# A change to a kernel

A Trainium2 kernel in raw Bass. Each change is traced through the code before it is run; then its result is given, and at the end why.

## The inputs

From the reference program:

~~~python
D_MODEL = 1024
BATCH = 1
SEQ = 512
DEPTH = 1
HEAD_DIM = 64
GRID_W = 64
NA_HEADS = 8
NA_KH = 8
NA_KW = 16
DIL_CONFIGS = ((128, 1), (512, 4), (2048, 16))
DIL_HEADS_PER_GROUP = 4
DIL_HEADS = DIL_HEADS_PER_GROUP * len(DIL_CONFIGS)
DIL_QBLOCK = 64
ROT_DIM = HEAD_DIM // 4
ROPE_THETA = 500000.0
D_FF = -(-8 * D_MODEL // (3 * 256)) * 256
EPS = 1e-6
NEG_INF = -1e30
WA = NA_HEADS * HEAD_DIM
WB = DIL_HEADS * HEAD_DIM
WB_OUT = DIL_HEADS_PER_GROUP * HEAD_DIM
W_IN = 3 * WA + 3 * WB + 2 * D_MODEL
f32 = jnp.float32
DEPTH_2 = 2
CTX_LEN = 256
N_MIXERS = 2
NORM_EPS = 1e-6
ATTN_HEADS = 16
ATTN_KV_HEADS = 4
HEAD_DIM_2 = D_MODEL // ATTN_HEADS
ATTN_GROUP = ATTN_HEADS // ATTN_KV_HEADS
Q_WIDTH = ATTN_HEADS * HEAD_DIM_2
KV_WIDTH = ATTN_KV_HEADS * HEAD_DIM_2
QKV_WIDTH = Q_WIDTH + 2 * KV_WIDTH
AXIS_DIM = HEAD_DIM_2 // 2
ROPE_THETA_2 = 10000.0
Q_BLOCK = 128
HGRN_WIDTH = D_MODEL
HGRN_EXPAND = 128
HGRN_HEADS = HGRN_WIDTH // HGRN_EXPAND
HGRN_DK = HGRN_EXPAND
def setup_inputs(seed=0):
    out = dict(first_inputs(seed))
    for name, value in second_inputs(seed + 1).items():
        if name != "x":
            out[name + "_2"] = value
    return out
def setup_inputs(seed=0):
    import zlib
    import numpy as np
    out = dict(_drawn_inputs(seed))
    spreads = {}
    factors = {'b_ada': 3.108,
     'g_norm1': 8.0,
     'g_norm2': 3.509,
     'b_gate': 8.0,
     'g_qa': 8.0,
     'g_ka': 8.0,
     'g_qb': 8.0,
     'g_kb': 8.0,
     'rpb': 8.0,
     'ctx_2': 4.189,
     'norm_mix_w_2': 3.746,
     'norm_ffn_w_2': 2.685,
     'attn_q_norm_2': 8.0,
     'attn_k_norm_2': 8.0,
     'hgrn_out_norm_2': 24.217}
    for name, (base, spread) in spreads.items():
        noise = np.random.default_rng([zlib.crc32(name.encode()), seed]).standard_normal(out[name].shape)
        drawn = base * np.exp(spread * noise) if base else spread * noise
        out[name] = __import__('jax').numpy.asarray(drawn.astype(out[name].dtype))
    for name, factor in factors.items():
        out[name] = (out[name] * factor).astype(out[name].dtype)
    return out
~~~

## The kernel

This version passes the check below. Parts that the changes do not touch are left out, as marked.

~~~python
from collections import namedtuple
from contextlib import ExitStack
import numpy as np
import concourse.bass as bass
from concourse import mybir
F32 = mybir.dt.float32
F32R = mybir.dt.float32r
BF16 = mybir.dt.bfloat16
U8 = mybir.dt.uint8
ALU = mybir.AluOpType
ACT = mybir.ActivationFunctionType
AX = mybir.AxisListType
NT = 512
NC = 256
# ... lines 15 to 82 left out
for _name, _c in (("b1", 48), ("b2", 48), ("b3", 48), ("g1", 8), ("g2", 8),
                  ("bg", 16), ("gqa", 1), ("gka", 1), ("gqb", 1), ("gkb", 1), ("nm0", 8), ("nm1", 8),
# ... lines 85 to 88 left out
def seg(a, n):
    return ((a, n),)
def ktiles(t0, n):
    return tuple(seg(128 * t, 128) for t in range(t0, t0 + n))
def flat(toks):
    for t in toks:
# ... lines 95 to 98 left out
def frozen(x):
    return type(x)(map(frozen, x)) if type(x) in (list, tuple) else x
class Cell:
    def __init__(self, ap, free=()):
        self.ap, self.rdy, self.free, self.busy = ap, [], list(free), False
class Ring:
    def __init__(self, aps, free=()):
# ... lines 106 to 109 left out
    def next(self):
        c = self.cells[self.n % len(self.cells)]
        self.n += 1
        return c
# ... lines 114 to 120 left out
        self.hi, self.lo, self.rdy, self.free = hi, lo, [], list(free)
# ... lines 122 to 125 left out
Silu = namedtuple("Silu", "x t_in t_done")
# ... lines 127 to 133 left out
VCopy = namedtuple("VCopy", "on dst src t_mm t_free t_done")
# ... lines 135 to 142 left out
Gate = namedtuple("Gate", "src out bias t_mm t_free t_done")
GMul = namedtuple("GMul", "sg src t_mm t_sg t_done")
# ... lines 145 to 168 left out
HOutB = namedtuple("HOutB", "o f r sg gain t_in t_nrm t_sg t_mul")
HOutC = namedtuple("HOutC", "f hi lo t_in t_free t_hi t_lo")
Final = namedtuple("Final", "x gain r t_in t_done")
class Waiter:
    def __init__(self, eng, sems):
        self.eng, self.sems, self.seen = eng, sems, {}
    def wait_ge(self, *toks):
        most = {}
        for name, v in flat(toks):
# ... lines 178 to 182 left out
def build_program(nc, t_in, out):
    plan = []
    count, last = {}, {}
    def put(step):
        plan.append(type(step)(*map(frozen, step)))
    def tick(name, n=1):
        count[name] = count.get(name, 0) + n
        last[name[0]] = (name, count[name])
        return (name, count[name])
# ... lines 192 to 194 left out
    def dma(queue, dst, src, *waits, name=None):
        if name is None:
            name = f"d{len(dma_names)}"
        if name not in dma_names:
            dma_names.append(name)
        put(Dma(queue, dst, src, list(waits), name))
        return tick(name, 16)
    base = [16512]
    def place(name, shape, dt, at):
        return nc.alloc_sbuf_tensor_at(name, shape, dt, offset=at)
    def fixed(name, n, dt=F32, size=4):
        at = base[0]
        base[0] += (n * size + 31) // 32 * 32
        return place(name, [128, n], dt, at), at
    XL, _ = fixed("XL", 8 * NT)
    XC, XC_at = fixed("XC", 8 * NC)
# ... lines 211 to 218 left out
    CONST, _ = fixed("CONST", 640)
    COL, _ = fixed("COL", NCOLS)
# ... lines 221 to 223 left out
    COEF, _ = fixed("COEF", 48)
    SMALL, _ = fixed("SMALL", 16)
    ROPE, _ = fixed("ROPE", 1024)
# ... lines 227 to 234 left out
    def take():
        return banks[free_banks.pop(0)]
    def give(b, *tok):
        b.free = list(flat(tok))
        free_banks.append(banks.index(b))
    def claim(on):
        if on:
            for i in range(4):
                banks[i].free = scores.cells[i // 2].free
                free_banks.append(i)
        else:
            for i in range(4):
                free_banks.remove(i)
            for i, c in enumerate(scores.cells):
                c.free = banks[2 * i].free + banks[2 * i + 1].free
    def col(name, k=0):
        return COL[:, COLS[name][0] + k:COLS[name][0] + k + 1]
    units, adas = [], []
    hbm = [0]
    def getunit(src, rows, cols):
        u = Unit()
        u.key = (src, rows, cols)
        u.nk, u.n = len(rows), sum(n for _, n in cols)
        u.k, u.first_at, u.rel, u.rel_at = len(units), len(plan), None, None
        locate(u)
        shape = lambda t: t[:, 0:u.sz].rearrange("p (k n) -> p k n", k=u.nk)
        u.buf = RAW[u.k % NRAW][:, 0:u.sz]
        u.w, u.hi, u.lo = shape(RAW[u.k % NRAW]), shape(SHI[u.k % NSPL]), shape(SLO[u.k % NSPL])
        u.raw, u.tok = f"d_raw{u.k % NRAW}", ("g_lo", u.k + 1)
        u.t_raw = (u.raw, 16 * (u.k // NRAW + 1))
        units.append(u)
        return u
    def locate(u):
        u.sz = u.nk * u.n
        u.off = hbm[0]
        hbm[0] += 128 * u.sz
    def getada(src, m, cell):
# ... lines 272 to 277 left out
        adas.append(u)
        return u
    def release(u, tok):
        u.rel, u.rel_at = tok, len(plan)
    def with_splits(steps):
        at, p = [], 0
        for u in units:
# ... lines 285 to 288 left out
            at.append((p, Split(u, units[u.k - NSPL].rel if u.k >= NSPL else None)))
        done, n = [], 0
        for i, st in enumerate(steps):
            while n < len(at) and at[n][0] <= i:
                done.append(at[n][1])
                n += 1
            done.append(st)
# ... lines 296 to 302 left out
    def arena(specs, free, end=END):
        at, rings = AR, {}
        for name, (n, cols, dt, size) in specs.items():
            aps = []
            for i in range(n):
                aps.append(place(f"{name}_{names[0]}", [128, cols], dt, at)[:, :])
# ... lines 309 to 343 left out
    def main_with(bg, main, every):
        for i, _ in enumerate(main, 1):
            if i % every == 0:
                next(bg, None)
    def bgz(main, every=4):
        i = 0
        for got in main:
# ... lines 351 to 354 left out
            if i % every == 0:
                next(bg, None)
            yield
    def some(bg, n):
        for _ in range(n):
            if next(bg, "end") == "end":
# ... lines 361 to 368 left out
    def slots(cells):
        for i, c in enumerate(cells):
# ... lines 371 to 380 left out
    def ada_tile(layer, m, u, cell):
# ... lines 382 to 384 left out
        put(Ada(u, cs, MODS[layer][:, n * m:n * m + n], col(("b1", "b2", "b3")[layer], m), cdump.ap, t_c, cdump.free))
        if n == 2:
            cdump.free = [(t[0], t[1] - 1)]
        cell.free, cell.at = [t], len(plan)
# ... lines 389 to 399 left out
    def mtok(layer, m):
        while (layer, m) not in mod_tok:
            next(background[0])
        return mod_tok[(layer, m)]
    coef_n = [0]
    def coef(layer, part, g, ctxv=0):
# ... lines 406 to 409 left out
        t_mod = [mtok(layer, 8 * part + k) for k in range(8)]
# ... lines 411 to 413 left out
    def broadcast_c(rows, cells, wait):
        toks = []
        for row, c in zip(rows, cells):
            d = dma("act", c, t_in["k_crow"][row, :].partition_broadcast(128), wait)
            t = tick("a_cs")
            put(Silu(c, d, t))
            toks.append(t)
        return toks
# ... lines 422 to 432 left out
        s.free = [t_add]
        sq.tok = [t_add]
    def rstd(sq):
        a = sq.cell.ap[:, 0:sq.T]
        b = take()
# ... lines 438 to 440 left out
        give(b, t_ln)
        return sq.cell, t_rs
    def norm_tile(k, xs, rdy, T, rs, cf, t_cf, sh, t_sh, W, h, h_free):
        (r, t_r), s = rs, W["f"].next()
        t1, t2 = tick("v_nf"), tick("a_nhi")
        put(NormA(xs[k], cf, r.ap[:, 0:T], s.ap[:, 0:T], T, [t_r, t_cf, rdy[k]], s.free, t1, h[k][0], sh, t_sh, h_free, t2))
        r.free = [t1]
        return k, s.ap[:, 0:T], s, sh, t1, t2
    def norm_low(k, x, s, sh, t1, t2, W, h, h_rdy, h_free):
        t3 = tick("v_nlo")
        put(NormB(x, sh, h[k][0], h[k][1], t1, t2, h_free, t3))
        s.free = [t2, t3]
# ... lines 453 to 462 left out
    def proj(u, c0, parts):
        toks = []
        for o, h, rdy, t_free in parts:
            for k in range(0, u.nk, 2):
                end = k + 2 >= u.nk
                terms = [(u.hi[:, j, c0:c0 + 128], u.lo[:, j, c0:c0 + 128], h[j][0], h[j][1], rdy[j])
                         for j in range(k, min(k + 2, u.nk))]
                work[0] += 3 * sum(h[j][0].shape[1] for j in range(k, min(k + 2, u.nk)))
                t = tick("p_mm") if end else None
                put(Chunk(o, terms, k == 0, end, [u.tok] + (t_free if k == 0 else []), t))
                if not end:
                    yield
            toks.append(t)
        return toks
    def accum(us_of, hid, parts, stats=()):
        m = 0
        while m < 8:
            ua, wide = us_of(128 * m)
            n = sum(u.nk for u in ua)
            for c in range(0, wide, 128):
                t_xs = []
                for c0, T, gate, X, x_rdy in parts:
                    b = take()
# ... lines 486 to 498 left out
                    t_xs.append(t2)
                    give(b, t2)
                if c + 128 == wide:
                    for u in ua:
                        release(u, t)
# ... lines 504 to 532 left out
    def headnorm(sq, bank, src, t_mm, T, gain, W, dst, t_dfree, views=None):
        s, t1 = sq
        b2 = take()
# ... lines 536 to 539 left out
        put(HNorm(s.ap[:, 0:T], b2.ap[:, 0:T], T, r.ap[:, 0:T], src, dst, dview, rview, gain, t1, b2.free, t2,
                  r.free, t3, t4, t_dfree, t5))
        s.free = [t2]
        give(b2, t3)
        r.free = [t5]
        give(bank, t5)
        return t5
    def roped(n, t_n, T, perm, W, dst, t_dfree, t_rope, dview=None, xview=None):
        b3 = take()
# ... lines 549 to 553 left out
        give(b3, t7)
        n.free = [t9]
        r2.free = [t9]
        return t9
    flipv = [0]
    def vproj(src, c0, ntok, lhs, dst, dtok, dfree):
        ua = [getunit(src, ktiles(4 * a, 4), seg(c0, 256)) for a in range(2)]
        for i in range(ntok):
            b = take()
            for a in range(2):
                u = ua[a]
                terms = []
                for k in range(4):
                    h, l, rdy = lhs(i, 4 * a + k)
                    terms.append((h, l, u.hi[:, k, :], u.lo[:, k, :], rdy))
                work[0] += 12 * 256
                t = tick("p_mm") if a else None
                put(Chunk(b.ap[:, 0:256], terms, a == 0, a == 1, [u.tok] + (b.free if a == 0 else []), t))
                if a == 0:
                    yield
            if i == ntok - 1:
                for u in ua:
                    release(u, t)
            flipv[0] ^= 1
            on = "a" if flipv[0] else "v"
            t2 = tick(on + "_vcopy")
            put(VCopy(on, dst(i), b.ap[:, 0:256], t, dfree, t2))
            give(b, t2)
            dtok.append(t2)
            yield
    flip = [0]
    def attention(items, W, finish):
        st, out_of = {}, {}
        def s1(pair):
            mms, t_q, used = [], [], []
            for it in pair:
                mm, t = it["scores"]()
                work[0] += 2 * sum(at.stop - at.start for at, _, _ in mm)
                mms.append(mm)
                t_q += t
                used.append((it["e"](), W["m"].next(), scores.next()))
# ... lines 595 to 600 left out
            for h, (it, (e, m, ps)) in enumerate(zip(pair, used)):
# ... lines 602 to 607 left out
        def s2(it):
            e, t_e = st[id(it)]
            nk = it["n"] // 128
            p = W["pt"].next()
            toks = []
            for j0 in range(0, nk, 3):
                j1 = min(nk, j0 + 3)
                b = take()
# ... lines 616 to 620 left out
                give(b, t2)
                toks.append(t2)
            e.free = [t_mm]
            st[id(it)] = (p, toks)
# ... lines 625 to 630 left out
        def s3(pair):
            ps, toks = zip(*(st.pop(id(it)) for it in pair))
            nk = pair[0]["n"] // 128
            b = take()
            vals = [[it["values"](j) for j in range(nk)] for it in pair]
            work[0] += 512 * nk
            t_mm = tick("p_pv")
            put(Pv([p.ap for p in ps], nk, b.ap[:, 0:128], [[v for v, _ in vs] for vs in vals], list(toks), vals[0][0][1],
                   b.free, t_mm))
            for p in ps:
                p.free = [t_mm]
            return b, t_mm
        pairs = [items[i:i + 2] for i in range(0, len(items), 2)]
        n = len(pairs)
        for i in range(n + 4):
            if 0 <= i - 1 < n:
                for it in pairs[i - 1]:
                    shares(it)
            if 0 <= i - 3 < n:
                out_of[i - 3] = s3(pairs[i - 3])
                yield
            if 0 <= i - 2 < n:
                for it in pairs[i - 2]:
                    s2(it)
                yield
            if i < n:
                for key in pairs[i][0].get("needs", ()):
                    yield from after(key)
                s1(pairs[i])
                if "scored" in pairs[i][1]:
                    emitted.add(pairs[i][1]["scored"])
                yield
            if 0 <= i - 3 < n:
                finish(pairs[i - 3][0], *out_of.pop(i - 3))
                if "done" in pairs[i - 3][1]:
                    emitted.add(pairs[i - 3][1]["done"])
    def out_split(bank, t_mm, src, hi, lo, t_free):
        t1, t2 = tick("a_ohi"), tick("v_olo")
        put(OutSplit(src, hi, lo, t_mm, t_free, t1, t2))
        give(bank, t2)
        return [t1, t2]
    def gates(layer, part, ctxv=0):
        return lambda m: (mod(layer, part, m, ctxv), mtok(layer, 8 * part + m))
    def hids(W):
        return [Hid(a.ap, b.ap, a.free) for a, b in zip(W["hh"].cells, W["hl"].cells)]
    def marked(items, needs, name):
        items[0]["needs"] = needs
        items[-1]["scored"] = name + " scored"
        items[-1]["done"] = name + " done"
        return items
    d_col = dma("sp", COL[:, :], t_in["k_cols"])
    c_at = END - 3 * 4 * USZ
    cb = [place(f"cb{i}", [128, USZ], F32, c_at + 4 * USZ * i)[:, :] for i in range(2)]
    cdump = Cell(place("cdump", [128, USZ], F32, c_at + 8 * USZ)[:, :])
    c1 = place("c1", [128, USZ], F32, XC_at)[:, :]
    cbc = {0: ([c1], broadcast_c([0], [c1], []))}
    d_const = dma("act", CONST[:, :], t_in["k_const"])
    d_xl = dma("act", XL[:, :].rearrange("p (k n) -> p k n", k=8), t_in["xT"].rearrange("(k p) n -> p k n", p=128))
    xl = [XL[:, NT * k:NT * k + NT] for k in range(8)]
    xc = [XC[:, NC * k:NC * k + NC] for k in range(8)]
    xl_rdy, xc_rdy = [[d_xl] for _ in range(8)], [[] for _ in range(8)]
    hl = [(HLh[:, NT * k:NT * k + NT], HLl[:, NT * k:NT * k + NT]) for k in range(8)]
    hc = [(HCh[:, NC * k:NC * k + NC], HCl[:, NC * k:NC * k + NC]) for k in range(8)]
    hl_rdy, hc_rdy = [[] for _ in range(8)], [[] for _ in range(8)]
    eps, tiny = SMALL[:, 0:1], SMALL[:, 5:6]
    gq8, gqb8, gaq8 = SMALL[:, 2:3], SMALL[:, 3:4], SMALL[:, 4:5]
    t_eps, t_g8 = tick("v_eps", 2), tick("v_g8", 3)
    put(Setup(d_col))
# ... lines 699 to 713 stand in the diff
    first = [m for k in range(8) for m in (k, 8 + k)]
    early = slots([Cell(place(f"early{i}", [128, USZ], F32, AR + 4 * USZ * i)[:, :]) for i in range(12)])
    loads = {m: ada_load(0, m, c) for m, c in zip(first, [None] * 2 + early)}
    st = Stats(NT, W)
    for k in range(8):
        square(st, k, xl[k], [d_xl])
    rs1 = rstd(st)
    vn = W["vb"].cells[0].ap[:, 0:2048].rearrange("p (t n) -> p t n", t=4)
    vn_tok, vn_read = [], []
    v_banks = [take() for _ in range(4)]
    def v_tiles(k):
        if k % 2 == 0:
            v_tiles.unit = getunit("w_in", ktiles(k, 2), seg(1024, 512))
        u, toks = v_tiles.unit, []
        for i, b in enumerate(v_banks):
            t = tick("p_mm") if k == 7 or k % 2 and i == 3 else None
            terms = [(hl[k][0][:, 128 * i:128 * i + 128], hl[k][1][:, 128 * i:128 * i + 128], u.hi[:, k % 2, :],
                      u.lo[:, k % 2, :], hl_rdy[k])]
            put(Chunk(b.ap, terms, k == 0, k == 7, [u.tok] + (b.free if k == 0 else []), t))
            toks.append(t)
        if k % 2:
            release(u, t)
        return toks
    def started():
        o = COEF[:, 0:8]
        late = None
        for k in range(9):
            if k < 8:
                for m in (k, 8 + k):
                    ada_tile(0, m, *(loads[m] if m in loads else ada_load(0, m)))
                t_cf = tick("v_coef")
                put(Coef(o[:, k:k + 1], MOD1[:, 8 + k:9 + k], col("g1", k), [mod_tok[(0, 8 + k)]]))
                now = norm_tile(k, xl, xl_rdy, st.T, rs1, o[:, k:k + 1], t_cf, MOD1[:, k:k + 1], mod_tok[(0, k)], W, hl, [])
            if late:
                norm_low(*late, W, hl, hl_rdy, [])
                toks = v_tiles(k - 1)
            late = now
        return toks
    coef_n[0] = 1
    toks = started()
    t_first = mod_tok[(0, 15)]
    for c in (W["va"].cells + W["qa"].cells + W["vb"].cells + W["qb"].cells + W["e"].cells):
        c.free = [t_first]
    MK = W["mk"].cells[0].ap.bitcast(BF16)
    d_mask = dma("pool", W["mk"].cells[0].ap, t_in["k_mask"], t_first)
    d_rope = dma("pool", ROPE[:, :], t_in["k_rope"][0], t_first)
    for i, (b, t) in enumerate(zip(v_banks, toks)):
        on = "av"[i % 2]
        vn_tok.append(tick(on + "_vcopy"))
        put(VCopy(on, vn[:, i, :], b.ap, t, t_first, vn_tok[-1]))
        give(b, vn_tok[-1])
    va = W["va"].cells[0].ap.rearrange("p (t n) -> p t n", t=4)
    va_tok = []
    vscr = nc.dram_tensor("vscr", [NT, 512], F32, kind="Internal").ap()
    vn_read.append(dma("act", vscr.rearrange("(t p) n -> p t n", p=128), vn, vn_tok))
    for t in range(4):
        src = vscr.rearrange("(r c) n -> c r n", r=8)[16 * t:16 * t + 16, :, :]
        va_tok.append(dma("act", va[:, t, :], src, vn_read, t_first))
    bg = ada(0, range(16, 48))
# ... lines 773 to 780 stand in the diff
        b = take()
        t, = yield from proj(u, 0, [(b.ap, hl, hl_rdy, b.free)])
        release(u, t)
        sq = squared(b.ap, t, NT, W)
# ... lines 785 to 794 stand in the diff
    windows = ((128, 256, 0), (0, 384, 256), (0, 256, 640))
    biases = {}
    def bias_load(n, t_free):
        if n < 24:
            c = W["bi"].next()
            k, h, wide = n % 6 // 2, 2 * (n // 6) + n % 2, windows[n % 6 // 2]
            biases[n] = (c.ap[:, 0:wide[1]], dma("act", c.ap[:, 0:wide[1]],
                                                 t_in["k_bias"][h, :, wide[2]:wide[2] + wide[1]], t_free,
                                                 name=f"d_bias{n % 5}"))
    def bias_done(n, tok):
        W["bi"].cells[n % 5].free = [tok]
        bias_load(n + 5, tok)
    for n in range(5):
        bias_load(n, t_first)
    def na_items(j):
        res = []
        for t in range(4):
            for h in range(2):
                k0, k1 = max(0, t - 1), min(3, t + 1)
                n = 128 * (k1 - k0 + 1)
                it = {"n": n, "t": t, "j": j, "h": h}
                block = 6 * j + 2 * (0, 1, 1, 2)[t] + h
                def scores(t=t, h=h, k0=k0, n=n, it=it, block=block):
                    q, k = qa_cells[("q", j)], qa_cells[("k", j)]
                    it["mask"] = biases[block]
                    p0 = 64 * h
                    return [(slice(0, n), q.ap[p0:p0 + 64, 128 * t:128 * t + 128],
                             k.ap[p0:p0 + 64, 128 * k0:128 * k0 + n])], [q.rdy, k.rdy]
                def scored_by(tok, t=t, h=h):
                    if t == 3 and h == 1:
                        qa_cells[("q", j)].free = [tok]
                        qa_cells[("k", j)].free = [tok]
                it["scores"], it["scored_by"], it["e"] = scores, scored_by, W["e"].next
                if t != 1:
                    it["masked"] = lambda tok, block=block: bias_done(block, tok)
                it["values"] = lambda jj, k0=k0, h=h: (va[:, k0 + jj, 128 * j + 64 * h:128 * j + 64 * h + 64], va_tok)
                res.append(it)
        return res
    def na_make(it, b, t_mm):
        j, t = it["j"], it["t"]
        v = lambda a: a.rearrange("p (r c) -> p c r", r=8)[:, 16 * t:16 * t + 16, :]
        src = b.ap[:, 0:128].rearrange("p (c r) -> p c r", r=8)
# ... lines 837 to 842 stand in the diff
        t, = yield from proj(u, 0, [(b.ap, hl, hl_rdy, b.free)])
# ... lines 844 to 856 stand in the diff
    e2 = Ring([place(f"e2_{i}", [128, 768], F32, e_at - 7680 + 3072 * i + 1536 * (i // 2))[:, :] for i in range(4)])
    def dl_e():
        if e2.n == 0:
            for c in e2.cells[0:2]:
                c.free = [c2.free for c2 in W["bi"].cells]
        if e2.n == 2:
            for c in e2.cells[2:4]:
                c.free = [c2.free for c2 in W["e"].cells]
        return e2.next()
    def dl_items(j):
        res = []
        for r in range(4):
            for h in range(2):
                it = {"n": 768, "r": r, "j": j, "h": h}
                def scores(r=r, h=h):
                    p0 = 64 * h
                    mms, toks = [], []
                    for g in range(3):
                        q, k = qb_cells[("q", g, j)], qb_cells[("k", g, j)]
                        o = (slice(0, 512), slice(512, 640), slice(640, 768))[g]
                        kk = k.ap[p0:p0 + 64, 0:512] if g == 0 else k.ap[p0:p0 + 64, 128 * r:128 * r + 128]
                        mms.append((o, q.ap[p0:p0 + 64, 128 * r:128 * r + 128], kk))
                        toks += [q.rdy, k.rdy]
                    return mms, toks
                def values(jj, r=r, h=h):
                    c = 128 * j + 64 * h
                    g, t = (0, jj) if jj < 4 else (jj - 3, r)
                    return vb[:, g, t, c:c + 64], vb_tok
                it["scores"], it["values"], it["e"] = scores, values, dl_e
                it["scored_by"] = lambda tok: None
                it["mask"] = (mdl[:, r, :], d_mask)
                res.append(it)
        return res
# ... lines 890 to 900 stand in the diff
            qb_cells[(w_, g, 1)] = Cell(qb2[i], na_done)
        return
        yield
    heads = []
    for j in range(4):
        heads += marked(na_items(j), [f"q {j}", f"k {j}"], f"na {j}")
    for j in range(2):
        heads += marked(dl_items(j), [f"dilated {w} {g} {j}" for g in range(3) for w in "qk"], f"dilated {j}")
# ... lines 909 to 920 stand in the diff
    def lat_part(gate):
        return (0, NT, gate, xl, xl_rdy)
    def ctx_part(gate):
        return (NT, NC, gate, xc, xc_rdy)
    def merge(W, hid, stats):
        for p in range(4):
            hs = [hid[(2 * p + q) % len(hid)] for q in range(2)]
            sgs = {}
# ... lines 929 to 942 stand in the diff
                u = getunit(src, ktiles(0, nk), seg(256 * p, 256))
                for q in range(2):
                    b = take()
                    t, = yield from proj(u, 128 * q, [(b.ap, o, ord_, b.free)])
                    if q == 1:
                        release(u, t)
                    sg, t1 = sgs[(q, off)]
                    t2 = tick("v_gmul")
                    put(GMul(sg.ap, b.ap, t, t1, t2))
                    give(b, t2)
                    sgs[(q, off)] = (sg, t2)
                    yield
            for q in range(2):
                (s1, t1), (s2, t2) = sgs[(q, 0)], sgs[(q, 8)]
                h = hs[q]
                t3, t4, t5 = tick("v_gsum"), tick("a_ghi"), tick("v_glo")
                put(GSum(s1.ap, s2.ap, h.hi, h.lo, [t1, t2], t3, h.free, t4, t5))
                s2.free = [t3]
                s1.free = [t4, t5]
                h.rdy = [t4, t5]
            yield
            if p:
                yield from accum(lambda c0, p=p: ([getunit("w_o", ktiles(2 * (p - 1), 2), seg(c0, 512))], 512),
                                 prev, [lat_part(gates(0, 2))])
            prev = hs
        yield from accum(lambda c0: ([getunit("w_o", ktiles(6, 2), seg(c0, 512))], 512),
                         prev, [lat_part(gates(0, 2))], stats)
    def ffn(W, hid, li, srcs, accs, stats):
        done = 0
        groups = [list(range(4 * g, min(4 * g + 4, FT))) for g in range(6)]
        pend = []
        def out_of(g):
            tiles = groups[g]
            def us(c0):
                wide = USZ // len(tiles)
                return [getunit(f"ffo{li}", ktiles(tiles[0], len(tiles)), seg(c0, wide))], wide
            return accum(us, [hid[i % len(hid)] for i in tiles], accs, stats if g == 5 else ())
        for i in range(FT):
            h = hid[i % len(hid)]
            u = getunit(f"ffi{li}", ktiles(0, 8), seg(128 * i, 128))
            bs = [take() for _ in srcs]
            ts_ = yield from proj(u, 0, [(b.ap[:, 0:T], hh, rdy, b.free) for b, (c0, T, hh, rdy) in zip(bs, srcs)])
            release(u, ts_[-1])
            f = W["f"].next()
            tf = []
            for b, t, (c0, T, _, _) in zip(bs, ts_, srcs):
                t1 = tick("a_silu")
                put(SiluF(b.ap[:, 0:T], f.ap[:, c0:c0 + T], t, f.free, t1))
                give(b, t1)
                tf.append(t1)
            yield
            u = getunit(f"ffi{li}", ktiles(0, 8), seg(2816 + 128 * i, 128))
            bs = [take() for _ in srcs]
            ts_ = yield from proj(u, 0, [(b.ap[:, 0:T], hh, rdy, b.free) for b, (c0, T, hh, rdy) in zip(bs, srcs)])
            release(u, ts_[-1])
            rdy_, fr = [], []
            for b, t, t1, (c0, T, _, _) in zip(bs, ts_, tf, srcs):
                t2, t3, t4 = tick("v_up"), tick("a_uhi"), tick("v_ulo")
                put(Up(f.ap[:, c0:c0 + T], b.ap[:, 0:T], h.hi[:, c0:c0 + T], h.lo[:, c0:c0 + T], t, t1, t2,
                               h.free, t3, t4))
                give(b, t2)
                fr += [t3, t4]
            f.free = fr
            h.rdy = fr
# ... lines 1007 to 1009 left out
            if i == groups[done][-1]:
                pend.append(done)
# ... lines 1012 to 1014 left out
    W = arena({"hh": (6, 512, F32R, 4), "hl": (6, 512, F32R, 4), "f": (4, 512, F32, 4), "r": (2, 512, F32, 4)}, blk, c_at)
# ... lines 1016 to 1018 left out
    cdump.free = blk
    bg = chain(ada(1, range(48)), ada(2, range(48)))
    background[0] = bg
    st = Stats(NT, W)
    main_with(bg, merge(W, hid, [st]), 8)
    put(Table("natural_log_exp_and_others"))
    obu = all_now()
    d_xc = dma("act", XC[:, :].rearrange("p (k n) -> p k n", k=8), t_in["ctxT"].rearrange("(k p) n -> p k n", p=128), obu)
    xc_rdy = [[d_xc] for _ in range(8)]
    d_rope2 = dma("act", ROPE[:, :], t_in["k_rope"][1], obu)
    hfree = all_now()
    cf, t_cf = coef(0, 4, "g2")
    norm(xl, xl_rdy, st, cf, t_cf, lambda k: (mod(0, 3, k), mtok(0, 24 + k)), W, hl, hl_rdy, hfree)
    st = Stats(NT, W)
    main_with(bg, ffn(W, hid, 0, [(0, NT, hl, hl_rdy)], [lat_part(gates(0, 5))], [st]), 9)
# ... lines 1034 to 1039 left out
    norm(xl, xl_rdy, st, cf, t_cf, lambda k: (mod(1, 0, k, 0), mtok(1, k)), W, hl, hl_rdy, hfree)
    cf, t_cf = coef(1, 1, "nm0", 1)
    norm(xc, xc_rdy, stc, cf, t_cf, lambda k: (mod(1, 0, k, 1), mtok(1, k)), W, hc, hc_rdy, hfree)
    claim(False)
    blk = all_now()
    W = arena({"f": (4, 512, F32, 4), "r": (2, 512, F32, 4), "hh": (3, TT, F32R, 4), "hl": (3, TT, F32R, 4),
               "q": (2, TT, F32, 4), "k": (2, TT, F32, 4), "v": (1, 6 * 256, F32, 4), "e": (4, TT, F32, 4),
               "pt": (2, TT, F32, 4), "m": (8, 8, F32, 4)}, blk, c_at)
    hid = hids(W)
    cat = [(0, NT, hl, hl_rdy), (NT, NC, hc, hc_rdy)]
    def proj2(u, cat):
        bs = [take() for _ in cat]
        toks = yield from proj(u, 0, [(b.ap[:, 0:T], hh, rdy, b.free) for b, (c0, T, hh, rdy) in zip(bs, cat)])
        release(u, toks[-1])
        return bs, toks
    def qk2(cell, cols, g, name):
        u = getunit("qkv", ktiles(0, 8), cols)
        b1 = take()
        t1, = yield from proj(u, 0, [(b1.ap, hl, hl_rdy, b1.free)])
        s1 = squared(b1.ap, t1, NT, W)
        yield
        b2 = take()
        t2, = yield from proj(u, 0, [(b2.ap[:, 0:NC], hc, hc_rdy, b2.free)])
        release(u, t2)
        s2 = squared(b2.ap[:, 0:NC], t2, NC, W)
        def tail():
            n = W["f"].next()
            t5 = headnorm(s1, b1, b1.ap, t1, NT, g, W, n.ap, n.free)
# ... lines 1068 to 1075 left out
    def lhs_cat(i, k):
        if i < 4:
            return lhs_nat(i, k)
# ... lines 1079 to 1088 left out
    def att_items(i, hslot):
        res = []
        todo = [("l", t, h) for t in range(4) for h in range(2)] + [("c", t, h) for t in range(2) for h in range(2)]
        for kind, t, h in todo:
            c0 = 128 * t + (0 if kind == "l" else NT)
            k0, n = (0, TT) if kind == "l" else (NT, NC)
# ... lines 1095 to 1101 left out
            def scored_by(tok, last=(kind == "c" and t == 1 and h == 1)):
# ... lines 1103 to 1106 left out
            it["values"] = lambda jj, kv=kv, t0=(0 if kind == "l" else 4): (v2[:, t0 + jj, 64 * kv:64 * kv + 64], v2_tok)
            res.append(it)
# ... lines 1109 to 1114 left out
    def out2(i, hs, stats=()):
        top = 8 * (i // 4) + i % 4
        rows = ((64 * top, 64), (64 * (top + 4), 64))
        return accum(lambda c0: ([getunit("awo", (rows,), seg(c0, 512))], 512),
                     [hs], [lat_part(gates(1, 2, 0)), ctx_part(gates(1, 2, 1))], stats)
    run(pipelined([qk2(kcells[0], seg(1024, 128), col("ak"), "k2 0"), qk2(kcells[1], seg(1152, 128), col("ak"), "k2 1"),
                   qtile(0), vproj("qkv", 1280, 6, lhs_cat, lambda i: v2[:, i, :], v2_tok, blk)]))
    heads, dense = [], []
    for i in range(8):
        heads += marked(att_items(i, hid[i % 3]), [f"q2 {i}"] + [f"out2 {i - 3}"] * (i > 2), f"att {i}")
    for i in range(8):
        if i < 7:
            dense += [after(f"att {i - 1} scored")] if i > 0 else []
            dense += [qtile(i + 1)]
        if i > 0:
            dense += [after(f"att {i - 1} done"), out2(i - 1, hid[(i - 1) % 3]), note(f"out2 {i - 1}")]
    weave((attention(heads, W, make2), 1.1), (pipelined(dense), 1.0))
# ... lines 1132 to 1136 left out
    norm(xl, xl_rdy, st, cf, t_cf, lambda k: (mod(1, 3, k, 0), mtok(1, 24 + k)), W, hl, hl_rdy, hfree)
    cf, t_cf = coef(1, 4, "nf0", 1)
    norm(xc, xc_rdy, stc, cf, t_cf, lambda k: (mod(1, 3, k, 1), mtok(1, 24 + k)), W, hc, hc_rdy, hfree)
    W = arena({"hh": (6, TT, F32R, 4), "hl": (6, TT, F32R, 4), "f": (4, TT, F32, 4), "r": (2, 512, F32, 4)}, all_now(), c_at)
    hid = hids(W)
    st, stc = Stats(NT, W), Stats(NC, W)
    main_with(bg, ffn(W, hid, 1, cat, [lat_part(gates(1, 5, 0)), ctx_part(gates(1, 5, 1))], [st, stc]), 6)
# ... lines 1144 to 1146 left out
    norm(xl, xl_rdy, st, cf, t_cf, lambda k: (mod(2, 0, k, 0), mtok(2, k)), W, hl, hl_rdy, hfree)
    cf, t_cf = coef(2, 1, "nm1", 1)
    norm(xc, xc_rdy, stc, cf, t_cf, lambda k: (mod(2, 0, k, 1), mtok(2, k)), W, hc, hc_rdy, hfree)
    blk = all_now()
    W = arena({"v": (1, 6 * 256, F32, 4), "xy": (4, 2 * TT, F32, 4), "kk": (2, TT, F32, 4), "q": (2, NT, F32, 4),
               "sg": (2, NT, F32, 4), "t": (2, TT + 1, F32, 4), "ek": (1, TT, F32, 4), "eq": (1, NT, F32, 4),
               "R": (1, 2 * NT, F32, 4), "A": (1, NT, F32, 4), "kt": (1, TT, F32, 4), "S": (4, 128, F32, 4),
               "f": (1, NT, F32, 4), "r": (1, NT, F32, 4), "hh": (2, NT, F32R, 4), "hl": (2, NT, F32R, 4),
               "hm": (1, 7 * 128, U8, 1), "pe": (4, 8, F32, 4), "de": (4, 8, F32, 4)}, blk)
    hid = hids(W)
    vx = Cell(place("vx", [128, 6 * 256], F32, XC_at)[:, :], blk)
# ... lines 1158 to 1163 left out
    put(HMask(W["hm"].cells[0].ap, c.ap[:, 0:896], dma("act", c.ap[:, 0:896], t_in["k_hmask"], blk), t_hm))
    c.free = [t_hm]
    d_rs = dma("act", RS, t_in["k_reset"], blk)
# ... lines 1167 to 1171 left out
    H = {}
    def parts_of(c):
        return c.ap[:, TT:2 * TT], c.ap[:, 0:TT]
    def hgate(h, d):
        u = getunit("hin", ktiles(0, 8), seg(2048 + 1024 * d + 128 * h, 128))
        if h > 1:
            yield from after(f"levels {h - 2}")
        bs, toks = yield from proj2(u, cat)
# ... lines 1180 to 1184 left out
        for b, t, (c0, T, _, _) in zip(bs, toks, cat):
            t1 = tick("v_zmax")
            put(ZMax(a.ap[:, c0:c0 + T], b.ap[:, 0:T], t, a.free, t1))
            give(b, t1)
            t_z.append(t1)
# ... lines 1190 to 1211 left out
    def hq(h):
        u = getunit("hin", ktiles(0, 8), seg(128 * h, 128))
        if h > 1:
            yield from after(f"levels {h - 2}")
        bs, toks = yield from proj2(u, cat[:1])
        q = W["q"].next()
        t = tick("a_qcopy")
        put(QCopy(q.ap, bs[0].ap, toks[0], q.free, t))
        give(bs[0], t)
# ... lines 1221 to 1224 left out
    def hg(h):
        u = getunit("hin", ktiles(0, 8), seg(1024 + 128 * h, 128))
        if h > 1:
            yield from after(f"head {h - 2}")
        bs, toks = yield from proj2(u, cat[:1])
        s = W["sg"].next()
        t = tick("v_zmax")
        put(ZMax(s.ap, bs[0].ap, toks[0], s.free, t))
        give(bs[0], t)
# ... lines 1234 to 1239 left out
    def hscan(h, O):
# ... lines 1241 to 1258 left out
        def turned(d, ek):
            kt, t_kt = W["kt"].next(), []
            for n0, n1 in ((0, 2), (2, 5)):
                b = take()
# ... lines 1263 to 1265 left out
                give(b, t2)
# ... lines 1267 to 1269 left out
        def read(d, n, S, eq, t_eq):
# ... lines 1271 to 1275 left out
            S.free.append(t)
# ... lines 1277 to 1284 left out
        for d in range(2):
            _, _, pend, dec, t_pd = H[(h, d)]
            S = []
            for n, i in enumerate(order[d]):
                b = take()
# ... lines 1290 to 1295 left out
                if S:
                    old.free.append(t2)
                give(b, t2)
                S.append(S2)
# ... lines 1300 to 1314 left out
    def hlevels(h, At, a_tok):
# ... lines 1316 to 1318 left out
        def left(lv):
# ... lines 1320 to 1326 left out
            for d, c in enumerate(cells):
                at, step = (0, b) if d == 0 else (b, -b)
                D.append(bass.AP(tensor=c.ap.tensor, offset=c.ap.offset + at,
                                 ap=[[2 * TT, 128], [2 * b, n], [TT + step, 2], [1, b]]))
                out.append(bass.AP(tensor=R.ap.tensor, offset=R.ap.offset + at,
# ... lines 1332 to 1334 left out
                piv.append(edge.unsqueeze(2).to_broadcast([128, n, 2, b]))
# ... lines 1336 to 1341 left out
        def right(lv):
            R, t_exp, t_q, on = done[lv]
            b = take()
# ... lines 1345 to 1349 left out
            give(b, t6)
# ... lines 1351 to 1360 left out
    def hhead(h):
# ... lines 1362 to 1371 left out
        kf.free = [kf.rdy, t]
        kb.free = [kb.rdy, t]
# ... lines 1374 to 1377 left out
        b = take()
        work[0] += 2048
        t1, t2 = tick("p_diag"), tick("a_diag")
        put(DiagQ(R.ap[:, 0:NT], q.ap, b.ap, At.ap, [t, q.rdy], b.free, t1, At.free, t2))
        R.free = [t1]
        give(b, t2)
# ... lines 1384 to 1391 left out
        O = take()
# ... lines 1393 to 1404 left out
        def tail():
# ... lines 1406 to 1412 left out
            t1 = tick("a_osq")
            put(HSquare(O.ap, f.ap, t, f.free, t1))
            yield
            yield
            b = take()
            work[0] += 2048
            t2, t3, t4 = tick("p_ostat"), tick("a_oln"), tick("a_ors")
            put(HOutA(f.ap, b.ap, r.ap, t1, b.free, t2, r.free, t3, t4))
            give(b, t3)
# ... lines 1422 to 1426 left out
            sg, hs = H[("g", h)], heads_out[h]
# ... lines 1428 to 1431 left out
            put(HOutB(O.ap, f.ap, r.ap, sg.ap, col("on", h), [t4, t2], t5, sg.rdy, t6))
            r.free = [t5]
            give(O, t5)
            sg.free = [t6]
# ... lines 1436 to 1443 left out
    def hwo(h0, stats=()):
        yield from after(f"head {h0 + 1}")
        yield from accum(lambda c0: ([getunit("hwo", ktiles(h0, 2), seg(c0, 512))], 512),
                         heads_out[h0:h0 + 2], [lat_part(gates(2, 2, 0))], stats)
        emitted.add(f"out of heads {h0}")
    def hv(p):
# ... lines 1450 to 1453 left out
        yield from vproj("hin", 4096 + 256 * p, 6, lhs_cat,
                         lambda i: c.ap.rearrange("p (t n) -> p t n", t=6)[:, i, :], c.rdy, c.free)
        emitted.add(f"v {p} of the mixer")
    spare = [place(f"late{i}", [128, NT], F32R, AR + at)[:, :] for i, at in enumerate((45056, 48160, 30720, 33792))]
    heads_out = [hid[h % 2] for h in range(6)] + [Hid(spare[0], spare[1], []), Hid(spare[2], spare[3], [])]
    dense = []
    for h in range(8):
        dense += [hgate(h, 0), hgate(h, 1), hq(h)]
        dense += [hv(h // 2)] if h % 2 == 0 else []
        dense += [hg(h)] + ([hwo(h - 3)] if h in (3, 5) else [])
    dense += [hwo(4)]
    weave((pipelined([hhead(h) for h in range(8)]), 0.36), (pipelined(dense), 1.0))
    W = {"f": W["R"], "r": W["r"]}
# ... lines 1467 to 1470 left out
    norm(xl, xl_rdy, st, cf, [t_cf, t_lb], lambda k: (mod(2, 3, k, 0), mtok(2, 24 + k)), W, hl, hl_rdy, hfree)
    W = arena({"hh": (6, NT, F32R, 4), "hl": (6, NT, F32R, 4), "f": (4, NT, F32, 4), "r": (2, 512, F32, 4)}, all_now())
# ... lines 1473 to 1478 left out
    for k in range(8):
        t = tick("v_out")
        put(Final(xl[k], col("fn", k), r.ap, [t_r, xl_rdy[k]], t))
        dma("sp", outv[k], xl[k], t)
    steps = with_splits(plan)
    with ExitStack() as ctx:
        S = {}
# ... lines 1486 to 1489 left out
        def _(eng):
# ... lines 1491 to 1494 left out
            for u in load_order():
                sp.wait_ge(u.t_free)
                src = t_in["k_w"][u.off:u.off + 128 * u.sz].rearrange("(p n) -> p n", p=128)
# ... lines 1498 to 1504 left out
        def _(eng):
# ... lines 1506 to 1530 left out
            def vcopy(st):
                if st.on == "a":
                    a.wait_ge(st.t_mm, st.t_free)
                    eng.activation(st.dst, st.src, ACT.Copy).then_inc(S["a_vcopy"], 1)
# ... lines 1535 to 1632 left out
            own = {Dma: dma_, Table: table, Silu: silu_c, Split: split, Square: square_, Rstd: rstd_, NormA: norm_a,
                   VCopy: vcopy, HSq: hsq, HNorm: hnorm, Score: score, Flip: flip_, OutSplit: osplit, Gate: gate,
# ... lines 1635 to 1688 left out
        def _(eng):
            v = Waiter(eng, S)
            def setup(st):
# ... lines 1692 to 1694 left out
                for o, c in ((gq8, "gqa"), (gqb8, "gqb"), (gaq8, "aq")):
                    eng.tensor_scalar(o, col(c), 0.125, None, ALU.mult).then_inc(S["v_g8"], 1)
# ... lines 1697 to 1708 left out
            def ada_(st):
# ... lines 1710 to 1712 left out
                for j, c in enumerate(st.cs):
# ... lines 1714 to 1757 left out
            def gmul(st):
                v.wait_ge(st.t_mm, st.t_sg)
                eng.tensor_tensor(st.sg, st.sg, st.src, ALU.mult).then_inc(S["v_gmul"], 1)
# ... lines 1761 to 1834 left out
            def hout_b(st):
# ... lines 1836 to 1839 left out
                eng.tensor_tensor(st.f, st.f, st.sg, ALU.mult).then_inc(S["v_omul"], 1)
# ... lines 1841 to 1847 left out
            own = {Setup: setup, Square: square_, NormA: norm_a, NormB: norm_b, Ada: ada_, Coef: coef_, VCopy: vcopy, HNorm: hnorm, HRope: hrope, Score: score, Flip: flip_,
# ... lines 1849 to 1855 left out
        def _(eng):
# ... lines 1857 to 1860 left out
            def chunk(st):
                p.wait_ge(st.waits)
                n = len(st.terms)
                for j, (lh, ll, rh, rl, t_h) in enumerate(st.terms):
# ... lines 1865 to 1904 left out
            def scan_t(st):
                p.wait_ge(st.t_in, st.t_bank)
                for j, i in enumerate(st.tiles):
# ... lines 1908 to 1938 left out
def small_columns(x):
# ... lines 1940 to 1942 left out
    parts = {
        "b1": fm(x["b_ada"][0]),
        "b2": fm(x["ada_b_2"][0]), "b3": fm(x["ada_b_2"][1]), "g1": fm(x["g_norm1"][0]), "g2": fm(x["g_norm2"][0]),
        "bg": fm(x["b_gate"][0]), "gqa": h2(x["g_qa"][0]), "gka": h2(x["g_ka"][0]), "gqb": h2(x["g_qb"][0]),
# ... lines 1947 to 1952 left out
def bias_windows(rpb):
# ... lines 1954 to 1959 left out
    for t, a, n in ((0, 128, 256), (1, 0, 384), (3, 0, 256)):
# ... lines 1961 to 1963 left out
        parts.append(np.where(inside, table, np.float32(-1e30))[:, :, a:a + n])
    return np.concatenate(parts, 2)
SOURCES = {
    "ada0": ("w_ada", 0), "ada1": ("ada_w_2", 0), "ada2": ("ada_w_2", 1), "w_in": ("w_in", 0),
# ... lines 1968 to 1972 left out
def pack_weights(x, units):
    w = np.empty(sum(128 * u.sz for u in units), np.float32)
    for u in units:
        name, layer = SOURCES[u.key[0]]
        m = x[name][layer]
        if len(u.key) == 2:
            w[u.off:u.off + 128 * u.sz] = m[:, 128 * u.key[1]:128 * u.key[1] + 128].T.reshape(-1)
# ... lines 1980 to 1986 left out
        w[u.off:u.off + 128 * u.sz] = b.reshape(u.nk, 128, u.n).transpose(1, 0, 2).reshape(-1)
    return w
def build(nc):
# ... lines 1990 to 1992 left out
    t = {n: nc.dram_tensor("in_" + n, s, F32, kind="ExternalInput").ap() for n, s in shapes.items()}
    t["k_w"] = nc.dram_tensor("in_k_w", [TOTAL_W], F32, kind="ExternalInput").ap()
    out = nc.dram_tensor("out_0", [1024, 512], F32, kind="ExternalOutput").ap()
# ... lines 1996 to 2016 left out
~~~

## The check

Each version is built for the chip and then run in the instruction-level simulator with its race detector on. The run must end, and the outputs must be finite and agree with the reference within bounds. A version can fail by a data race, a semaphore race, a deadlock, NaN or inf, wrong values, a read of memory that it has not written, or a refusal by the build. The simulator fills memory that was never written with NaN and refuses most reads of bytes that still belong to an earlier tile. The race detector takes semaphore waits and drains, with what follows from them, as order. Queue order serves between TensorE's matmuls and transposes, except in the row-tile case below; on another engine it does not order a compute instruction's write after an earlier compute instruction's read, whatever the distance. It also counts as data races, when nothing orders them, two engines on one PSUM bank and 32-partition quadrant, reads included; two matmuls from different row tiles of one tiling mode into one bank and quadrant; and two Pool instructions in which different Q7 cores both read or both write the same 16 partitions, the cores being counted from each operand's start partition. A wait on an engine's compute instruction covers its earlier compute instructions. Most reads of SBUF or PSUM bytes last written under another tensor's name are refused, padding included.

## Change 1, to the kernel above

~~~diff
--- before.py
+++ after.py
@@ -699,15 +699,15 @@
     put(Table("natural_log_exp_and_others"))
     W = arena({"va": (1, 4 * 512, F32, 4), "qa": (4, 512, F32, 4), "vb": (1, 3 * 4 * 256, F32, 4),
                "qb": (6, 512, F32, 4), "mk": (1, 1536, F32, 4), "bi": (5, 384, F32, 4), "e": (4, 384, F32, 4),
-               "pt": (2, 768, F32, 4), "f": (4, 512, F32, 4), "r": (2, 512, F32, 4),
+               "f": (4, 512, F32, 4), "pt": (2, 768, F32, 4), "r": (2, 512, F32, 4),
                "m": (8, 8, F32, 4)}, [])
     qb2 = [place(f"qb2_{i}", [128, 512], F32, AR + 2048 * i)[:, :] for i in range(6)]
     oah = place("oah", [128, 4 * NT], F32R, HCh_at)
     oal = place("oal", [128, 4 * NT], F32R, HCl_at)
-    obh = place("obh", [128, 2 * NT], F32R, XC_at)
-    obl = place("obl", [128, 2 * NT], F32R, XC_at + 4096)
+    obs = [[place(f"ob{n}{j}", [128, NT], F32R, XC_at + (4096, 0)[j] + 2048 * i)[:, :] for i, n in enumerate("hl")]
+           for j in range(2)]
     oa = [(oah[:, NT * k:NT * k + NT], oal[:, NT * k:NT * k + NT]) for k in range(4)]
-    ob = [(obh[:, NT * k:NT * k + NT], obl[:, NT * k:NT * k + NT]) for k in range(2)]
+    ob = [tuple(o) for o in obs]
     oa_rdy, ob_rdy = [[] for _ in range(4)], [[] for _ in range(2)]
     MK = W["mk"].cells[0].ap
     stage = place("mstage", [128, 4224], F32, AR)
@@ -773,8 +773,6 @@
     background.append(bg)
     def lhs_nat(i, k):
         return hl[k][0][:, 128 * i:128 * i + 128], hl[k][1][:, 128 * i:128 * i + 128], hl_rdy[k]
-    def lhs_dl(i, k):
-        return hl[k][0][:, i:NT:4], hl[k][1][:, i:NT:4], hl_rdy[k]
     qa_cells, qb_cells = {}, {}
     def na_qk(j, which):
         u = getunit("w_in", ktiles(0, 8), seg(128 * j + (0 if which == "q" else 512), 128))
@@ -785,10 +783,12 @@
         c = W["qa"].next()
         def tail():
             views = ("p (c r) -> p c r", "p (r c) -> p c r")
+            yield
             c.rdy = [headnorm(sq, b, b.ap, t, NT, gq8 if which == "q" else col("gka"), W, c.ap, c.free, views)]
             qa_cells[(which, j)] = c
+            yield
+            yield
             emitted.add(f"{which} {j}")
-            yield
         yield
         return tail()
     mdl = MK.rearrange("p (r n) -> p r n", r=4)
@@ -837,6 +837,16 @@
         oa_rdy[j] += out_split(b, t_mm, src, v(oa[j][0]), v(oa[j][1]), [])
     vb = W["vb"].cells[0].ap.rearrange("p (g t n) -> p g t n", g=3, t=4)
     vb_tok = []
+    v4 = [nc.dram_tensor(f"v4_{g}", [NT, 256], F32, kind="Internal").ap() for g in range(3)]
+    v4_tok = {}
+    def dl_values(g):
+        toks = []
+        yield from vproj("w_in", 1536 + 1536 + 256 * g, 4, lhs_nat, lambda i: vb[:, g, i, :], toks, vn_read)
+        v4_tok[g] = dma("act", v4[g].rearrange("(t p) n -> p t n", p=128), vb[:, g], toks)
+    def dl_turned(g):
+        vb_tok.append(dma("act", vb[:, g], v4[g].rearrange("(p t) n -> p t n", t=4), v4_tok[g]))
+        return
+        yield
     def dl_qk(j, g, which):
         u = getunit("w_in", ktiles(0, 8), seg((1536 if which == "q" else 1536 + 768) + 256 * g + 128 * j, 128))
         b = take()
@@ -844,13 +854,15 @@
         release(u, t)
         sq = squared(b.ap, t, NT, W)
         def tail():
+            yield
             c, n = qb_cells[(which, g, j)], W["f"].next()
             t5 = headnorm(sq, b, b.ap, t, NT, gqb8 if which == "q" else col("gkb"), W, n.ap, n.free)
             yield
             yield
             c.rdy = [roped(n, t5, NT, perm1, W, c.ap, c.free, d_rope, "p (r s) -> p r s", "p (s r) -> p r s")]
+            yield
+            yield
             emitted.add(f"dilated {which} {g} {j}")
-            yield
         yield
         return tail()
     e_at = AR + 54784
@@ -890,11 +902,25 @@
     def dl_make(it, b, t_mm):
         j, r = it["j"], it["r"]
         ob_rdy[j] += out_split(b, t_mm, b.ap[:, 0:128], ob[j][0][:, r:NT:4], ob[j][1][:, r:NT:4],
-                               [mtok(0, 47)])
+                               [mtok(0, 47)] if j else [])
     for g in range(3):
         for w_ in ("q", "k"):
             qb_cells[(w_, g, 0)] = W["qb"].cells[2 * g + (w_ == "k")]
     run(bgz(pipelined([na_qk(0, "q"), na_qk(0, "k")])))
+    gated = {}
+    def gate_proj(m, off, W):
+        u = getunit("w_in", ktiles(0, 8), seg(3840 + 128 * (off + m), 128))
+        b = take()
+        t, = yield from proj(u, 0, [(b.ap, hl, hl_rdy, b.free)])
+        release(u, t)
+        return b, t, W["f"].next()
+    def early_gate(q, off):
+        b, t, sg = yield from gate_proj(q, off, W)
+        t1 = tick("a_vcopy")
+        put(VCopy("a", sg.ap, b.ap, t, sg.free, t1))
+        give(b, t1)
+        gated[(q, off)] = (sg, t1)
+        yield
     def qb2_cells():
         na_done = all_now()
         for i, (g, w_) in enumerate([(g, w_) for g in range(3) for w_ in ("q", "k")]):
@@ -909,12 +935,14 @@
     dense = []
     for j in range(1, 4):
         dense += [after(f"na {j - 2} scored")] if j > 1 else []
-        dense += [na_qk(j, "q"), na_qk(j, "k")]
-        g = j - 1
-        dense += [vproj("w_in", 1536 + 1536 + 256 * g, 4, lhs_dl, lambda i, g=g: vb[:, g, i, :], vb_tok, vn_read)]
-    dense += [dl_qk(0, g, w) for g in range(3) for w in "qk"]
+        dense += [na_qk(j, "q")]
+        dense += [dl_turned(j - 2)] if j > 1 else []
+        dense += [na_qk(j, "k"), dl_values(j - 1)]
+    dense += [dl_qk(0, 0, "q"), dl_turned(2), dl_qk(0, 0, "k")]
+    dense += [dl_qk(0, g, w) for g in (1, 2) for w in "qk"]
     dense += [after("na 3 done"), qb2_cells()]
     dense += [dl_qk(1, g, w) for g in range(3) for w in "qk"]
+    dense += [early_gate(q, off) for q in range(2) for off in (0, 8)]
     dense += [some(bg, 32)]
     first_out = lambda it, b, t: (na_make if "t" in it else dl_make)(it, b, t)
     weave((attention(heads, W, first_out), 0.6), (bgz(pipelined(dense)), 1.0))
@@ -929,14 +957,17 @@
             for q in range(2):
                 for off in (0, 8):
                     m = 2 * p + q
-                    u = getunit("w_in", ktiles(0, 8), seg(3840 + 128 * (off + m), 128))
-                    b = take()
-                    t, = yield from proj(u, 0, [(b.ap, hl, hl_rdy, b.free)])
-                    release(u, t)
-                    sg = W["f"].next()
+                    b = None
+                    if p == 0:
+                        sg, t = gated[(q, off)]
+                        src = sg.ap
+                    else:
+                        b, t, sg = yield from gate_proj(m, off, W)
+                        src = b.ap
                     t1 = tick("a_gate")
-                    put(Gate(b.ap, sg.ap, col("bg", off + m), t, sg.free, t1))
-                    give(b, t1)
+                    put(Gate(src, sg.ap, col("bg", off + m), t, sg.free, t1))
+                    if b:
+                        give(b, t1)
                     sgs[(q, off)] = (sg, t1)
                     yield
             for off, src, nk, o, ord_ in ((0, "w_proj_a", 4, oa, oa_rdy), (8, "w_proj_b", 2, ob, ob_rdy)):
~~~

### Trace

1. The hunks in order.
 - First arena: `"f"` moves ahead of `"pt"`. `obh`/`obl` become four `[128, NT]` tensors in the XC bytes.
 - `lhs_dl` goes. The `na_qk` tail gets a yield before the head norm, and two after it.
 - New `v4_0..2` in DRAM, `dl_values`, `dl_turned`, six more DMAs on the act queue.
 - The `dl_qk` tail gets a leading yield, and `emitted.add` moves later.
 - `dl_make` waits on `mtok(0, 47)` only for j = 1.
 - `gate_proj`, `early_gate` and `gated`: four gate projections parked in first-arena `f` cells.
 - `dense` is reordered. `merge` takes p = 0 from `gated`.

2. Arena bytes from AR: va 8192, qa to 16384, vb to 28672, qb to 40960, mk to 47104, bi to 54784, e to 60928. Formerly pt ended at 67072 and f at 75264. Now f is 60928 to 69120 and pt 69120 to 75264. r still ends at 79360 and m at 79616. `e2` cells start at 47104, 50176, 54784 and 57856 and end by 60928, so they meet neither f nor pt. `e_at = AR + 54784` still holds. The sum is unchanged.

3. XC bytes: `XC_at + (4096, 0)[j] + 2048 * i`. Pair 0 takes 4096..8192, pair 1 takes 0..4096. `c1` is `[128, USZ]` at `XC_at`. A `getunit` of 8 k-tiles by 128 columns is 1024 floats, and `ffo` uses `USZ//len(tiles)` by 4, so USZ is taken as 1024 and c1 covers 0..4096. Does dropping the wait for j = 0 race with the ada reads of c1? Pair 0 lies above c1, and XC itself is loaded only after `obu = all_now()`. Pair 1 keeps `[mtok(0, 47)]`. Each tensor is fully written by r = 0..3 over `r:NT:4` before `merge` reads it under the same name. The dropped wait is harmless.

4. Is layer 0's ada still finished before the new `background[0]`? j = 1 still calls `mtok(0, 47)`, and `some(bg, 32)` remains last in `dense`. Yes.

5. V values. Old: `lhs_dl` gave row p of tile i as token i + 4p. New: `vproj` with `lhs_nat` gives token 128t + p. The store `"(t p) n -> p t n"` makes a v4 row equal to its token. The load `"(p t) n -> p t n", t=4` puts token 4p + t at `vb[p, g, t]`. The two agree, for p = 0, t = 3 (token 3) and p = 127, t = 3 (token 511) alike. Both sides are 128 partitions outermost with 256-float runs, legal for a plain DMA from the act queue.

6. Order on vb. The vproj copies wait on `vn_read`, the DMA that reads `vn` from those bytes. The store waits on `toks`, four copies alternating between ACT and VectorE. It is put after `yield from vproj`, so the list is complete when `frozen` copies it. The load waits on `v4_tok[g]`, the store's full completion of 16. The Trainium skill's DMA page says a DMA reading what an earlier DMA wrote needs that semaphore, not a shared queue, and here it is waited on. The same wait covers rewriting vb after the store read it. Each unnamed DMA gets its own semaphore name, so no count is shared between two in flight.

7. Does `Pv` see all of `vb_tok`? The list is frozen at `put`. `dl_turned(0)` comes in j = 2, `dl_turned(1)` in j = 3, `dl_turned(2)` after `dl_qk(0, 0, "q")`. Dilated items need `dilated k 2 0`, whose body comes later in `dense`, so all three tokens exist. `v4_tok[g]` exists too: `dl_values(0)` ends j = 1 before `dl_turned(0)`, and `dl_values(2)` precedes `dl_turned(2)`. `pipelined` is left out; bodies are taken in list order, as the `after(...)`, `qb2_cells()` items require.

8. Could ACT block in a cycle? The store waits on copies earlier in the plan, and those wait on matmuls earlier still. Every new wait points backward. No cycle.

9. PSUM banks. The tail holds its bank one yield longer. At most one dense bank, one tail bank, one from `s3` held until `finish`, and one transient (`b2`, `b3` or the `s2` bank) are live. With two-bank score cells on banks 0 to 3, four remain. An early gate holds one and gives it back after the copy. The four suffice, provided only one tail holds a bank; a lingering `na_qk` tail gives its bank at its second step.

10. The f ring has four cells, and `early_gate` never marks its cell as in use. Can a parked gate be overwritten? After gate 0 takes a cell, one further stray `next()` would make gate 3 land on gate 0's. The candidate is the tail of `dl_qk(1, 2, "k")`. Its steps are: yield; `W["f"].next()` with the head norm; two yields; `roped`; two yields. `gate_proj` has 4 chunks with 3 yields, and calls `W["f"].next()` only after the last chunk, at its fourth step. If the tail advances one step per body step, it takes its cell at step 2, before gate 0. Then with s at x and n at x+1, the gates take x+2, x+3, x, x+1. `s.free = [t2]` is set in `headnorm` and `n.free = [t9]` in `roped`, both before gates 2 and 3 reuse those cells. Attention draws on `e`, `m`, `pt`, never on `f`. The stepping rule is in left-out lines, so this closes only for one step per step, or for a tail run earlier.

11. Do the parked cells survive the next arena? The merge arena is hh to 12288, hl to 24576, f to 32768, r to 36864: below 60928. `cb` starts at `c_at = END - 12288`. The attention arena ending by c_at sums to 67840, which alone does not prove 69120. The first arena's fit gives only END at least AR + 79616, so c_at at least AR + 67328, which does not prove it either. The parked f ends at 69120, likely below c_at; the old position to 75264 might not have been. So the move likely has this purpose, and `cb` likely stays clear of it.

12. `merge`, p = 0: `sg, t = gated[(q, off)]`, `src = sg.ap`, and `Gate` works in place on ACT waiting on t, an `a_vcopy` count carried by the copy itself. The copy reads PSUM and writes fp32 SBUF on ScalarE, which is legal. `GMul` waits on `a_gate`, `GSum` on both. For p ≥ 1, `gate_proj(m, off, W)` uses merge's own ring, whose 4 cells serve 4 gates, with `s1.free` and `s2.free` set before reuse. `b = None` skips `give`. `early_gate` runs inside `weave`, before W is rebound.

13. Weights: the same units are created in another order, so `TOTAL_W` still matches, and offsets follow `locate`. Each unit is released after its last chunk.

14. Weighing: no fault is established. The riskiest new access is gate 3's copy into a ring of four unmarked cells, closed by the tail taking `n` at its second step, before gate 0's `W["f"].next()`. The next risk is the vb round trip, closed by `v4_tok[g]`. The forecast is a pass, with wrong values as the remaining danger if the left-out stepping differs.

Verdict before the run: it passes the check (chance of passing: 82 in 100).

### Result

The version passed the check. It also gave the right result on a Trainium2 chip.

## Why change 1 passed

A near version failed with a data race:

~~~text
RaceCondition: Single-core race (core 0)
READ(f_29_105) without proper synchronization with prior op WRITE(cb0_74) which is Activation instruction #272, but this READ is only synchronized with Activation instructions through #270.
Prior Instruction I-1854 : ACT Activation wait:S[s_d22]>=16 out=[dt.float32@cb0_74_set:[[1024, 128], [1, 1024]]] in=[dt.float32@cb0_74_set:[[1024, 128], [1, 1024]], 0, 1, 0] func=ActivationFunctionType.Silu  update:S[s_a_cs]++1
[cut]
~~~

From that version to this one:

~~~diff
--- before.py
+++ after.py
@@ -700,5 +700,5 @@
     W = arena({"va": (1, 4 * 512, F32, 4), "qa": (4, 512, F32, 4), "vb": (1, 3 * 4 * 256, F32, 4),
                "qb": (6, 512, F32, 4), "mk": (1, 1536, F32, 4), "bi": (5, 384, F32, 4), "e": (4, 384, F32, 4),
-               "pt": (2, 768, F32, 4), "f": (4, 512, F32, 4), "r": (2, 512, F32, 4),
+               "f": (4, 512, F32, 4), "pt": (2, 768, F32, 4), "r": (2, 512, F32, 4),
                "m": (8, 8, F32, 4)}, [])
     qb2 = [place(f"qb2_{i}", [128, 512], F32, AR + 2048 * i)[:, :] for i in range(6)]
~~~

The parked gates could most easily have broken on placement. `early_gate` leaves them in first-arena `f` cells, and `merge` reads those cells after the merge arena has replaced W and after the `Silu` into `cb0` has been issued.

`cb0` is placed at `c_at = END - 3 * 4 * USZ`, counted from the far end. In the near version `"pt"` came before `"f"`, so f ran from AR+67072 to AR+75264. Its message pairs a write of `cb0_74` by the `Silu` activation with a read of `f_29_105` that is ordered only through Activation #270, while the write is #272. By the tensor numbering that cell is likely the fourth f cell, AR+73216 to AR+75264; the reader is cut off, but is likely a `Gate` of `merge`.

The two versions differ only in the order of `"f"` and `"pt"`. With `"f"` first, f ends at AR+69120 and `"pt"` takes the bytes up to AR+75264. Nothing parked lives in pt: `s3` frees each pt cell after its `Pv`, and attention ends before `merge`.

The deciding rule is that a value kept across an arena change must lie outside everything written there before its last read; `cb0` itself is placed before the first arena and only written later. It comes from the code's offsets; the message shows the overlap.

The trace in hindsight. The forecast was right. Step 11 pointed to it: the merge arena ends at 36864, f at 69120, and c_at is AR+72896. It also suspected that the old end, 75264, "might not have been" clear of `cb`; the near run confirms it. Steps 7, 9 and 10 rest on the left-out `pipelined`, and step 3 infers USZ. The simulator pass settles for this schedule that no parked gate was overwritten, that the banks sufficed and that the `vb` round trip was ordered; the chip run gave the right result too.

To carry over. When a change keeps a value in a pool cell past the point where the next arena is laid out, compare that cell's byte range with every tensor placed or rewritten before the value's last read, including ones placed from the far end.
